# A change to a kernel

A Trainium2 kernel in Tile. Each change is traced through the code before it is run; then its result is given, and at the end why.

## The inputs

From the reference program:

~~~python
D_MODEL = 1024
BATCH = 1
SEQ = 256
DEPTH = 1
N_MEM = 256
CONV_CH = D_MODEL
CONV_WIDTH = 31
N_HEADS = 8
HEAD_DIM = D_MODEL // N_HEADS
ATTN_W = N_HEADS * HEAD_DIM
IDX_HEADS = 8
IDX_DIM = 64
TOPK_MAX = 256
Q_BLOCK = 128
X_HEADS = 4
X_HEAD_DIM = 128
X_W = X_HEADS * X_HEAD_DIM
D_FF = 4 * D_MODEL
EPS = 1e-6
IN_SIZES = (CONV_CH, CONV_CH, ATTN_W, ATTN_W, ATTN_W, IDX_HEADS * IDX_DIM, IDX_DIM, IDX_HEADS, D_MODEL, D_MODEL)
IN_WIDTH = sum(IN_SIZES)
kernel_name = "hybrid_conformer_dsa_gated_block"
_drawn_inputs = setup_inputs
def setup_inputs(seed: int = 0) -> dict:
    key = jax.random.key(seed)
    ks = jax.random.split(key, 24)
    f32 = jnp.float32
    def w(k, shape, fan_in):
        return jax.random.normal(k, shape, f32) * (fan_in ** -0.5)
    def gain(k, shape):
        return 1.0 + 0.02 * jax.random.normal(k, shape, f32)
    def bias(k, shape):
        return 0.02 * jax.random.normal(k, shape, f32)
    return {
        "x": jax.random.normal(ks[0], (BATCH, SEQ, D_MODEL), f32),
        "mem": jax.random.normal(ks[1], (BATCH, N_MEM, D_MODEL), f32),
        "norm_mix_g": gain(ks[2], (DEPTH, D_MODEL)),
        "w_in": w(ks[3], (DEPTH, D_MODEL, IN_WIDTH), D_MODEL),
        "b_gate": bias(ks[4], (DEPTH, 2 * D_MODEL)),
        "conv_w": w(ks[5], (DEPTH, CONV_WIDTH, CONV_CH), CONV_WIDTH),
        "conv_b": bias(ks[6], (DEPTH, CONV_CH)),
        "conv_ln_g": gain(ks[7], (DEPTH, CONV_CH)),
        "conv_ln_b": bias(ks[8], (DEPTH, CONV_CH)),
        "w_conv_out": w(ks[9], (DEPTH, CONV_CH, D_MODEL), CONV_CH),
        "w_attn_out": w(ks[10], (DEPTH, ATTN_W, D_MODEL), ATTN_W),
        "w_mix_out": w(ks[11], (DEPTH, D_MODEL, D_MODEL), D_MODEL),
        "norm_x_g": gain(ks[12], (DEPTH, D_MODEL)),
        "norm_mem_g": gain(ks[13], (DEPTH, D_MODEL)),
        "wx_q": w(ks[14], (DEPTH, D_MODEL, X_W), D_MODEL),
        "wx_kv": w(ks[15], (DEPTH, D_MODEL, 2 * X_W), D_MODEL),
        "wx_o": w(ks[16], (DEPTH, X_W, D_MODEL), X_W),
        "norm_ffn_g": gain(ks[17], (DEPTH, D_MODEL)),
        "w_ff1": w(ks[18], (DEPTH, D_MODEL, D_FF), D_MODEL),
        "w_ff2": w(ks[19], (DEPTH, D_FF, D_MODEL), D_FF),
        "norm_final_g": gain(ks[20], (D_MODEL,)),
    }
def setup_inputs(seed=0):
    import zlib
    import numpy as np
    out = dict(_drawn_inputs(seed))
    spreads = {}
    factors = {'norm_mix_g': 3.263,
     'b_gate': 8.0,
     'conv_b': 3.866,
     'conv_ln_g': 7.228,
     'conv_ln_b': 8.0,
     'norm_x_g': 8.0,
     'norm_mem_g': 8.0,
     'norm_ffn_g': 9.772,
     'norm_final_g': 8.86}
    for name, (base, spread) in spreads.items():
        noise = np.random.default_rng([zlib.crc32(name.encode()), seed]).standard_normal(out[name].shape)
        drawn = base * np.exp(spread * noise) if base else spread * noise
        out[name] = __import__('jax').numpy.asarray(drawn.astype(out[name].dtype))
    for name, factor in factors.items():
        out[name] = (out[name] * factor).astype(out[name].dtype)
    return out
~~~

## The kernel

This version passes the check below.

~~~python
from contextlib import ExitStack
import concourse.bass as bass
import concourse.tile as tile
from concourse import mybir
from concourse.masks import make_identity
from concourse._compat import with_exitstack
F32 = mybir.dt.float32
F32R = mybir.dt.float32r
BF16 = mybir.dt.bfloat16
AF = mybir.ActivationFunctionType
ALU = mybir.AluOpType
AX = mybir.AxisListType
PSUM = bass.MemoryType.PSUM
P = 128
D = 1024
S = 256
KT = D // P
EPS = 1e-6
TAPS = 31
NH = 8
HD = 128
XH = 4
K_TOP = 64
IDX_SCALE = float((8 ** -0.5) * (64 ** -0.5))
ATT_SCALE = float(HD ** -0.5)
NEG_FILL = -1.0e38
NEG_TAKEN = -3.4e38
NEG_BIAS = -1.0e30
STREAM = (
    [("conv", i) for i in range(4)]
    + [("qi", i) for i in range(2)]
    + [("ki", 0)]
    + [("conv", i) for i in range(4, 8)]
    + [("gc", i) for i in range(4)]
    + [("ga", i) for i in range(4)]
    + [("v", i) for i in range(4)]
    + [(n, i) for i in range(4) for n in ("q", "k")]
    + [("xk", i) for i in range(2)]
    + [("ao", i) for i in range(4)]
    + [("co", i) for i in range(4)]
    + [("mix", i) for i in range(4)]
    + [("xq", i) for i in range(2)]
    + [("xv", i) for i in range(2)]
    + [("xo", i) for i in range(2)]
    + [("f1", 0)]
    + [(n, i) for i in range(15) for n, i in (("f1", i + 1), ("f2", i))]
    + [("f2", 15)]
)
INDEX = {c: n for n, c in enumerate(c for c in STREAM if c[0] != "ki")}
NK = 136
N_CHUNK = KT * S
class Counted:
    def __init__(self, engine, price):
        self.engine, self.price, self.total = engine, price, 0.0
    def __getattr__(self, name):
        fn = getattr(self.engine, name)
        def call(*args, **kwargs):
            out = kwargs["out"] if "out" in kwargs else args[0]
            n = 1
            for d in out.shape[1:]:
                n *= d
            self.total += self.price(n, args, kwargs)
            return fn(*args, **kwargs)
        return call
def pe_price(n, args, kwargs):
    return n / 2.4 * (1 if args[1].dtype == F32R else 4) + 3
def dve_price(n, args, kwargs):
    return (n + 70) / 0.96
@with_exitstack
def block_kernel(ctx, tc, x, xt, mem, memt, wst, wki, vecs, convw, out):
    nc = tc.nc
    ctx.enter_context(tc.manual_schedule())
    pe = Counted(nc.tensor, pe_price)
    dve = Counted(nc.vector, dve_price)
    act = nc.scalar.activation
    cst = ctx.enter_context(tc.tile_pool(name="cst", bufs=1))
    big = ctx.enter_context(tc.tile_pool(name="big", bufs=1))
    raws = ctx.enter_context(tc.tile_pool(name="raws", bufs=3))
    highs = ctx.enter_context(tc.tile_pool(name="highs", bufs=3))
    lows = ctx.enter_context(tc.tile_pool(name="lows", bufs=3))
    work = ctx.enter_context(tc.tile_pool(name="work", bufs=2))
    small = ctx.enter_context(tc.tile_pool(name="small", bufs=4))
    psum = ctx.enter_context(tc.tile_pool(name="psum", bufs=2, space=PSUM))
    def t8(name, dt=F32, shape=(P, KT, S)):
        return big.tile(list(shape), dt, tag="t8", bufs=12, name=name)
    def w2(name, dt=F32, shape=(P, 512)):
        return work.tile(list(shape), dt, tag="w2", bufs=8, name=name)
    def bank(tag, bufs, name):
        return psum.tile([P, 512], F32, tag=tag, bufs=bufs, name=name)
    def ps_mm(name):
        return bank("mm", 2, name)
    def ps_acc(name):
        return bank("acc", 4, name)
    def ps_aux(name):
        return bank("aux", 2, name)
    loaded, prepared = {}, {}
    nload = [0]
    split_jobs = []
    low_jobs = []
    def load():
        if nload[0] >= len(STREAM):
            return
        key = STREAM[nload[0]]
        raw = raws.tile([P, N_CHUNK], F32, tag="raw", name=f"raw{nload[0]}")
        hi = highs.tile([P, N_CHUNK], F32R, tag="hi", name=f"hi{nload[0]}")
        lo = lows.tile([P, N_CHUNK], F32R, tag="lo", name=f"lo{nload[0]}")
        n = KT * NK if key[0] == "ki" else N_CHUNK
        src = wki if key[0] == "ki" else wst[INDEX[key]]
        parts = 2 if nload[0] < 2 else 1
        for q in range(parts):
            ns = slice(q * n // parts, (q + 1) * n // parts)
            nc.sync.dma_start(raw[:, ns], src[:, ns])
        nload[0] += 1
        prepared[key] = (hi, lo)
        for q in range(2):
            split_jobs.append((raw, hi, lo, slice(q * n // 2, (q + 1) * n // 2), q))
    def split_high():
        if split_jobs:
            raw, hi, lo, ns, q = split_jobs.pop(0)
            act(hi[:, ns], raw[:, ns], AF.Copy)
            low_jobs.append((raw, hi, lo, ns, q))
    def split_low():
        if low_jobs:
            raw, hi, lo, ns, q = low_jobs.pop(0)
            dve.tensor_tensor(out=lo[:, ns], in0=raw[:, ns], in1=hi[:, ns].bitcast(F32), op=ALU.subtract)
            if q == 1:
                load()
    def weights(kind, i, kt):
        hi, lo = prepared.pop((kind, i))
        n = KT * NK if kind == "ki" else N_CHUNK
        return (
            hi[:, :n].rearrange("p (k n) -> p k n", k=kt),
            lo[:, :n].rearrange("p (k n) -> p k n", k=kt),
        )
    chains, fill = [], []
    def tick():
        split_low()
        split_high()
        for c in list(chains):
            if next(c, "end") == "end":
                chains.remove(c)
        while fill and dve.total < pe.total:
            fill.pop(0)()
        dve.total = max(dve.total, pe.total - 2000)
    def finish(chain):
        while chain in chains:
            tick()
    def start(gen):
        chains.append(gen)
        return gen
    def split(hi, lo, src):
        act(hi, src, AF.Copy)
        dve.tensor_tensor(out=lo, in0=src, in1=hi.bitcast(F32), op=ALU.subtract)
    def mm3(ps, ah, al, bh, bl, start, stop):
        pe.matmul(ps, ah, bh, start=start, stop=False)
        pe.matmul(ps, ah, bl, start=False, stop=False)
        pe.matmul(ps, al, bh, start=False, stop=stop)
    def tile_b(ps, w, ct, x2, nkt=KT):
        cs = slice(ct * P, ct * P + P)
        for kt in range(nkt):
            mm3(ps[:, :S], w[0][:, kt, cs], w[1][:, kt, cs], x2[0][:, kt, :], x2[1][:, kt, :], kt == 0, kt == nkt - 1)
    def form_b(kind, i, x2, after):
        w = weights(kind, i, KT)
        for ct in range(2):
            ps = ps_mm(f"ps_{kind}{i}{ct}")
            tile_b(ps, w, ct, x2)
            after(2 * i + ct, ps[:, :S])
            tick()
    def copy_to(dst):
        return lambda ct, ps: act(dst[:, ct, :], ps, AF.Copy)
    x_rm = t8("x_rm", F32, (P, 2, D))
    for rb in range(2):
        nc.sync.dma_start(x_rm[:, rb, :], x[rb * P : (rb + 1) * P, :])
    vec = cst.tile([P, 80], F32, name="vec")
    nc.gpsimd.dma_start(vec, vecs)
    bgc, bga, cvb, lng, lnb, g_mix, g_mem, g_x, g_ffn, g_out = (vec[:, 8 * j : 8 * j + 8] for j in range(10))
    cw = cst.tile([P, KT, TAPS], F32, name="cw")
    load()
    load()
    load()
    nc.sync.dma_start(cw, convw.rearrange("p (k t) -> p k t", k=KT))
    zero = w2("zero")
    nc.vector.memset(zero, 0.0)
    zero_r = cst.tile([P, 512], F32R, name="zero_r")
    nc.vector.tensor_copy(zero_r, zero)
    ident = cst.tile([P, P], F32, name="ident")
    make_identity(nc, ident)
    half = cst.tile([P, 2], F32, name="half")
    nc.gpsimd.memset(half, -0.5)
    onesd = cst.tile([P, 2], F32, name="onesd")
    nc.gpsimd.memset(onesd, 1.0 / D)
    kiz = cst.tile([P, 2, S], F32, name="kiz")
    nc.gpsimd.memset(kiz, 0.0)
    ps = ps_aux("ps_warm")
    for j in range(16):
        nc.tensor.matmul(ps, zero_r[:, :P], zero_r, start=True, stop=True)
    def power(ms, name):
        rs = small.tile([P, 2], F32, tag="rs", name=f"rs_{name}")
        nc.gpsimd.tensor_tensor(out=rs, in0=ms, in1=half, op=ALU.pow)
        return rs
    def row_square(src, rb, ss):
        junk = w2(f"junk_{src.name if hasattr(src, 'name') else ''}{rb}", BF16, (P, D))
        act(junk, src[:, rb, :], AF.Square, accum_out=ss[:, rb : rb + 1])
    def mean(sums, name):
        ps = ps_aux(f"ps_{name}")
        for rb in range(2):
            pe.matmul(ps[:, 2 * rb : 2 * rb + 2], sums[:, rb * P : rb * P + P], onesd, start=True, stop=True)
        return ps[:, :4].rearrange("p (r t) -> p r t", r=2)[:, :, 0]
    def rsqrt(sums, name):
        ms = small.tile([P, 2], F32, tag="ms", name=f"ms_{name}")
        dve.tensor_scalar(ms, mean(sums, name), EPS, None, ALU.add)
        return power(ms, name)
    def spread(cols, name):
        ps = ps_aux(f"ps_{name}")
        for rb in range(2):
            pe.transpose(ps[:, rb * P : rb * P + P], cols[:, rb : rb + 1].to_broadcast([P, P]), ident)
        return ps[:, :S]
    def scaled_parts(hi, lo, src, gain):
        act(hi, src, AF.Copy, scale=gain)
        dve.scalar_tensor_tensor(out=lo, in0=src, scalar=gain, in1=hi.bitcast(F32), op0=ALU.mult, op1=ALU.subtract)
    n2 = t8("n_h", F32R), t8("n_l", F32R)
    ss = small.tile([P, 2], F32, tag="ss", name="ss_n")
    ptn = [ps_acc(f"pt_n{c}") for c in range(4)]
    for rb in range(2):
        row_square(x_rm, rb, ss)
        ms = small.tile([P, 1], F32, tag="ms1", name=f"ms_n{rb}")
        dve.tensor_scalar(ms, ss[:, rb : rb + 1], 1.0 / D, EPS, ALU.mult, ALU.add)
        rs = small.tile([P, 1], F32, tag="rs1", name=f"rs_n{rb}")
        nc.gpsimd.tensor_tensor(out=rs, in0=ms, in1=half[:, 0:1], op=ALU.pow)
        dve.tensor_scalar(x_rm[:, rb, :], x_rm[:, rb, :], rs[:, 0:1], None, ALU.mult)
        for kt in range(KT):
            pe.transpose(ptn[kt // 2][:, (kt % 2) * S + rb * P : (kt % 2) * S + rb * P + P],
                         x_rm[:, rb, kt * P : kt * P + P], ident)
        if rb == 0:
            split_high()
            split_low()
    for kt in range(KT):
        scaled_parts(n2[0][:, kt, :], n2[1][:, kt, :], ptn[kt // 2][:, (kt % 2) * S : (kt % 2) * S + S],
                     g_mix[:, kt : kt + 1])
        if kt == 3:
            split_high()
            split_low()
    split_high()
    pe.total = dve.total = 0.0
    mem2 = t8("mem_h", F32R), t8("mem_l", F32R)
    rs_m = cst.tile([P, 2], F32, name="rs_m")
    mrb = cst.tile([P, S], F32, name="mrb")
    def memory():
        mem_rm = t8("mem_rm", F32, (P, 2, D))
        mem_t = t8("mem_t")
        nc.sync.dma_start(mem_rm, mem.rearrange("(r p) d -> p r d", p=P))
        nc.sync.dma_start(mem_t, memt)
        yield
        yield
        yield
        ss = small.tile([P, 2], F32, tag="ss", name="ss_m")
        for rb in range(2):
            row_square(mem_rm, rb, ss)
            yield
        dve.tensor_scalar(ss, ss, 1.0 / D, EPS, ALU.mult, ALU.add)
        nc.gpsimd.tensor_tensor(out=rs_m, in0=ss, in1=half, op=ALU.pow)
        yield
        act(mrb, spread(rs_m, "mrb"), AF.Copy)
        for kt in range(KT):
            scaled_parts(mem2[0][:, kt, :], mem2[1][:, kt, :], mem_t[:, kt, :], g_mem[:, kt : kt + 1])
            yield
    u = t8("u")
    acc = t8("acc")
    usum = cst.tile([P, S], F32, tag="sums", bufs=2, name="usum")
    def tap(t, s):
        def go():
            j = TAPS - 1 - s
            if s == 0:
                dve.tensor_scalar(acc[:, t, :], u[:, t, :], cw[:, t, j : j + 1], cvb[:, t : t + 1], ALU.mult, ALU.add)
            else:
                dve.scalar_tensor_tensor(out=acc[:, t, s:], in0=u[:, t, : S - s], scalar=cw[:, t, j : j + 1],
                                         in1=acc[:, t, s:], op0=ALU.mult, op1=ALU.add)
            if s == TAPS - 1 and t > 0:
                nc.gpsimd.tensor_tensor(out=usum, in0=acc[:, 0, :] if t == 1 else usum, in1=acc[:, t, :], op=ALU.add)
        return go
    def conv_in(i):
        w = weights("conv", i, KT)
        psg = ps_mm(f"ps_convg{i}")
        tile_b(psg, w, 1, n2)
        sg = w2(f"sg{i}", F32, (P, S))
        act(sg, psg[:, :S], AF.Sigmoid)
        tick()
        psa = ps_mm(f"ps_conva{i}")
        tile_b(psa, w, 0, n2)
        dve.tensor_tensor(out=u[:, i, :], in0=psa[:, :S], in1=sg, op=ALU.mult)
        for s in range(TAPS):
            fill.append(tap(i, s))
        tick()
    for i in range(4):
        conv_in(i)
        if i == 1:
            start(memory())
    qi_t = t8("qi_t", F32, (P, 4, S))
    for i in range(2):
        form_b("qi", i, n2, copy_to(qi_t))
    wk = weights("ki", 0, KT)
    ps = ps_mm("ps_ki")
    tile_b(ps, wk, 0, n2)
    for j in range(2):
        act(kiz[j * 64 : j * 64 + 64, j, :], ps[j * 64 : j * 64 + 64, :S], AF.Copy)
    tick()
    wi = cst.tile([P, 2, 8], F32, name="wi")
    for rb in range(2):
        ps = ps_aux(f"ps_wi{rb}")
        rows = slice(rb * P, rb * P + P)
        for kt in range(KT):
            mm3(ps[:, :8], n2[0][:, kt, rows], n2[1][:, kt, rows], wk[0][:, kt, P:NK], wk[1][:, kt, P:NK],
                kt == 0, kt == KT - 1)
        dve.tensor_scalar(wi[:, rb, :], ps[:, :8], IDX_SCALE, None, ALU.mult)
    tick()
    bias = [cst.tile([P, P * (qb + 1)], F32, name=f"bias{qb}") for qb in range(2)]
    def causal(t, qb, value):
        tail = t[:, qb * P :]
        nc.gpsimd.affine_select(out=tail, in_=tail, pattern=[[-1, P]], compare_op=ALU.is_ge, fill=value,
                                base=0, channel_multiplier=1)
    def choose(qb, score):
        def turn(r):
            def go():
                m8 = small.tile([P, 8], F32, tag="m8", name=f"m8_{qb}_{r}")
                dve.max(out=m8, in_=score)
                dve.match_replace(out=score, in_to_replace=m8, in_values=score, imm_value=NEG_TAKEN)
            return go
        def mask():
            dve.tensor_scalar(bias[qb], score, -3.3e38, NEG_BIAS, ALU.is_gt, ALU.mult)
            causal(bias[qb], qb, NEG_BIAS)
        return [turn(r) for r in range(K_TOP // 8)] + [mask]
    def index_scores():
        for qb in range(2):
            nk = P * (qb + 1)
            score = cst.tile([P, nk], F32, name=f"score{qb}")
            for hp in range(4):
                ps = ps_acc(f"ps_idx{qb}{hp}").rearrange("p (j n) -> p j n", j=2)
                pe.matmul(ps[:, :, :nk], qi_t[:, hp, qb * P : qb * P + P], kiz[:, :, :nk], start=True, stop=True)
                rl = w2(f"rl{qb}{hp}", F32, (P, 2, S))
                act(rl[:, :, :nk], ps[:, :, :nk], AF.Relu)
                yield
                for j in range(2):
                    h = 2 * hp + j
                    if h == 0:
                        dve.tensor_scalar(score, rl[:, j, :nk], wi[:, qb, 0:1], None, ALU.mult)
                    else:
                        dve.scalar_tensor_tensor(out=score, in0=rl[:, j, :nk], scalar=wi[:, qb, h : h + 1], in1=score,
                                                 op0=ALU.mult, op1=ALU.add)
            causal(score, qb, NEG_FILL)
            yield
            fill[:0] = choose(qb, score)
    start(index_scores())
    for i in range(4, 8):
        conv_in(i)
    gc_t, ga_t = t8("gc_t"), t8("ga_t")
    for kind, dst, b in (("gc", gc_t, bgc), ("ga", ga_t, bga)):
        for i in range(4):
            form_b(kind, i, n2,
                   lambda ct, ps: act(dst[:, ct, :], ps, AF.Sigmoid, bias=b[:, ct : ct + 1]))
    def form_a(kind, hf, x2, dst, scale):
        accs = [ps_acc(f"ps_{kind}{hf}{rb}") for rb in range(2)]
        for kq in range(2):
            wh, wl = weights(kind, 2 * hf + kq, 4)
            for rb in range(2):
                rows = slice(rb * P, rb * P + P)
                for k in range(4):
                    kt = kq * 4 + k
                    mm3(accs[rb], x2[0][:, kt, rows], x2[1][:, kt, rows], wh[:, k, :], wl[:, k, :],
                        kt == 0, kt == KT - 1)
                if kq == 1:
                    act(dst[:, rb, hf * 512 : hf * 512 + 512], accs[rb], AF.Copy, scale=scale[rb])
                tick()
    v_rm = t8("v_rm", F32, (P, 2, D))
    for hf in range(2):
        form_a("v", hf, n2, v_rm, (1.0, 1.0))
    o2 = t8("o_h", F32R), t8("o_l", F32R)
    parts = (slice(0, P), slice(P, 3 * P))
    def head(h, q, k):
        yield
        ps = ps_aux(f"ps_s{h}")
        pe.matmul(ps[:, 0:P], q[:, 0:P], k[:, 0:P], start=True, stop=True)
        pe.matmul(ps[:, P : 3 * P], q[:, P:S], k, start=True, stop=True)
        t = w2(f"att_t{h}", F32, (P, 3 * P))
        mx = small.tile([P, 2], F32, tag="mx", name=f"mx{h}")
        sm = small.tile([P, 2], F32, tag="sm", name=f"sm{h}")
        for qb in range(2):
            dve.tensor_tensor_reduce(out=t[:, parts[qb]], in0=ps[:, parts[qb]], in1=bias[qb], scale=1.0,
                                     scalar=-3.0e38, op0=ALU.add, op1=ALU.max, accum_out=mx[:, qb : qb + 1])
        dve.tensor_scalar(mx, mx, -ATT_SCALE, None, ALU.mult)
        yield
        p = w2(f"att_p{h}", F32, (P, 3 * P))
        for qb in range(2):
            act(p[:, parts[qb]], t[:, parts[qb]], AF.Exp, bias=mx[:, qb : qb + 1], scale=ATT_SCALE,
                accum_out=sm[:, qb : qb + 1])
        yield
        dve.reciprocal(sm, sm)
        for qb in range(2):
            dve.tensor_scalar(p[:, parts[qb]], p[:, parts[qb]], sm[:, qb : qb + 1], None, ALU.mult)
        yield
        pt = ps_aux(f"ps_pt{h}")
        for j in range(3):
            pe.transpose(pt[:, j * P : j * P + P], p[:, j * P : j * P + P], ident)
        ptr = w2(f"ptr{h}", F32, (P, 3 * P))
        act(ptr, pt[:, : 3 * P], AF.Copy)
        yield
        po = ps_acc(f"ps_o{h}")
        hs = slice(h * HD, h * HD + HD)
        pe.matmul(po[:, 0:P], v_rm[:, 0, hs], ptr[:, 0:P], start=True, stop=True)
        pe.matmul(po[:, P:S], v_rm[:, 0, hs], ptr[:, P : 2 * P], start=True, stop=False)
        pe.matmul(po[:, P:S], v_rm[:, 1, hs], ptr[:, 2 * P : 3 * P], start=False, stop=True)
        split(o2[0][:, h, :], o2[1][:, h, :], po[:, :S])
    def qk(name):
        return big.tile([P, 2, S], F32, tag="qk", bufs=4, name=name)
    for i in range(4):
        q, k = qk(f"q{i}"), qk(f"k{i}")
        form_b("q", i, n2, lambda ct, ps: act(q[:, ct % 2, :], ps, AF.Copy))
        def after_k(ct, ps):
            act(k[:, ct % 2, :], ps, AF.Copy)
            start(head(ct, q[:, ct % 2, :], k[:, ct % 2, :]))
        form_b("k", i, n2, after_k)
    kv = t8("kv", F32, (P, 2, XH * S))
    kx = kv[:, 0, :].rearrange("p (h n) -> p h n", h=XH)
    vx = kv[:, 1, :].rearrange("p (r n) -> p r n", r=2)
    for i in range(2):
        form_b("xk", i, mem2,
               lambda ct, ps: dve.tensor_tensor(out=kx[:, ct, :], in0=ps, in1=mrb, op=ALU.mult))
    while chains:
        tick()
    h_t = t8("h_t")
    nc.sync.dma_start(h_t, xt)
    u2 = t8("u_h", F32R), t8("u_l", F32R)
    def layer_norm():
        mu = small.tile([P, 2], F32, tag="mu", name="mu")
        dve.tensor_copy(mu, mean(usum, "mu"))
        mub = spread(mu, "mub").unsqueeze(1).to_broadcast([P, 2, S])
        vs = w2("vs", F32, (P, 2, S))
        for c in range(4):
            cs = slice(2 * c, 2 * c + 2)
            dve.tensor_tensor(out=acc[:, cs, :], in0=acc[:, cs, :], in1=mub, op=ALU.subtract)
            if c == 0:
                act(vs, acc[:, cs, :], AF.Square)
            else:
                sq = w2(f"sq_vr{c}", F32, (P, 2, S))
                act(sq, acc[:, cs, :], AF.Square)
                dve.tensor_tensor(out=vs, in0=vs, in1=sq, op=ALU.add)
            if c % 2 == 1:
                yield
        dve.tensor_tensor(out=vs[:, 0, :], in0=vs[:, 0, :], in1=vs[:, 1, :], op=ALU.add)
        rs = rsqrt(vs[:, 0, :], "vr")
        yield
        rsb = spread(rs, "rsb").unsqueeze(1).to_broadcast([P, 2, S])
        for c in range(4):
            cs = slice(2 * c, 2 * c + 2)
            dve.tensor_tensor(out=acc[:, cs, :], in0=acc[:, cs, :], in1=rsb, op=ALU.mult)
            for t in (2 * c, 2 * c + 1):
                act(acc[:, t, :], acc[:, t, :], AF.Silu, scale=lng[:, t : t + 1], bias=lnb[:, t : t + 1])
            split(u2[0][:, cs, :], u2[1][:, cs, :], acc[:, cs, :])
            if c % 2 == 1:
                yield
    ln = []
    def attn_out(ct, ps):
        dve.tensor_tensor(out=ga_t[:, ct, :], in0=ps, in1=ga_t[:, ct, :], op=ALU.mult)
        if not fill and not ln:
            ln.append(start(layer_norm()))
    for i in range(4):
        form_b("ao", i, o2, attn_out)
    while fill:
        fill.pop(0)()
    if not ln:
        ln.append(start(layer_norm()))
    finish(ln[0])
    m2 = t8("mix_h", F32R), t8("mix_l", F32R)
    def gated(ct, ps):
        dve.tensor_tensor(out=gc_t[:, ct, :], in0=ps, in1=gc_t[:, ct, :], op=ALU.mult)
        dve.tensor_tensor(out=gc_t[:, ct, :], in0=gc_t[:, ct, :], in1=ga_t[:, ct, :], op=ALU.add)
        split(m2[0][:, ct, :], m2[1][:, ct, :], gc_t[:, ct, :])
    for i in range(4):
        form_b("co", i, u2, gated)
    def residual(x2, g, sums):
        def go(ct, ps):
            dve.tensor_tensor(out=h_t[:, ct, :], in0=ps, in1=h_t[:, ct, :], op=ALU.add)
            scaled_parts(x2[0][:, ct, :], x2[1][:, ct, :], h_t[:, ct, :], g[:, ct : ct + 1])
            add_square(sums, ct)
        return go
    def add_square(sums, ct):
        if ct == 0:
            act(sums, h_t[:, ct, :], AF.Square)
        else:
            sq = w2(f"sq{nload[0]}_{ct}", F32, (P, S))
            act(sq, h_t[:, ct, :], AF.Square)
            dve.tensor_tensor(out=sums, in0=sums, in1=sq, op=ALU.add)
    c2 = t8("cx_h", F32R), t8("cx_l", F32R)
    cx_s = cst.tile([P, S], F32, tag="sums", bufs=2, name="cx_s")
    for i in range(4):
        form_b("mix", i, m2, residual(c2, g_x, cx_s))
    sc = small.tile([P, 2], F32, tag="sc", name="sc")
    nsc = small.tile([P, 2], F32, tag="nsc", name="nsc")
    ox2 = t8("ox_h", F32R, (P, XH, S)), t8("ox_l", F32R, (P, XH, S))
    qx = t8("qx", F32, (P, XH, S))
    def cross_scale():
        rs = rsqrt(cx_s, "cx")
        yield
        dve.tensor_scalar(sc, rs, ATT_SCALE, None, ALU.mult)
        dve.tensor_scalar(nsc, rs, -ATT_SCALE, None, ALU.mult)
    def cross_head(h):
        yield
        ps = ps_acc(f"ps_xs{h}").rearrange("p (r n) -> p r n", r=2)
        for rb in range(2):
            pe.matmul(ps[:, rb, :], qx[:, h, rb * P : rb * P + P], kx[:, h, :], start=True, stop=True)
        mx = small.tile([P, 2], F32, tag="mx", name=f"xmx{h}")
        dve.tensor_reduce(out=mx, in_=ps, axis=AX.X, op=ALU.max)
        dve.tensor_tensor(out=mx, in0=mx, in1=nsc, op=ALU.mult)
        sm = small.tile([P, 2], F32, tag="sm", name=f"xsm{h}")
        p = w2(f"xp{h}", F32, (P, 2, S))
        for rb in range(2):
            act(p[:, rb, :], ps[:, rb, :], AF.Exp, bias=mx[:, rb : rb + 1], scale=sc[:, rb : rb + 1],
                accum_out=sm[:, rb : rb + 1])
        yield
        dve.reciprocal(sm, sm)
        for rb in range(2):
            dve.tensor_scalar(p[:, rb, :], p[:, rb, :], sm[:, rb : rb + 1], None, ALU.mult)
        yield
        pt = ps_aux(f"ps_xpt{h}").rearrange("p (k n) -> p k n", k=2)
        for rb in range(2):
            for kb in range(2):
                pe.transpose(pt[:, kb, rb * P : rb * P + P], p[:, rb, kb * P : kb * P + P], ident)
        ptr = w2(f"xptr{h}", F32, (P, 2, S))
        act(ptr, pt, AF.Copy)
        yield
        while not values_ready:
            yield
        po = ps_aux(f"ps_xo{h}")
        for kb in range(2):
            pe.matmul(po[:, :S], vx[:, kb, h * HD : h * HD + HD], ptr[:, kb, :], start=kb == 0, stop=kb == 1)
        split(ox2[0][:, h, :], ox2[1][:, h, :], po[:, :S])
    values_ready = []
    heads = []
    def after_xq(ct, ps):
        act(qx[:, ct, :], ps, AF.Copy)
        heads.append(start(cross_head(ct)))
    start(cross_scale())
    for i in range(2):
        form_b("xq", i, c2, after_xq)
    form_a("xv", 0, mem2, vx, (rs_m[:, 0:1], rs_m[:, 1:2]))
    values_ready.append(True)
    finish(heads[1])
    def open_banks(name):
        banks = [ps_acc(f"ps_{name}{c}") for c in range(4)]
        for b in banks:
            pe.matmul(b, zero_r[:, :P], zero_r, start=True, stop=False)
        return [banks[ct // 2][:, (ct % 2) * S : (ct % 2) * S + S] for ct in range(KT)]
    def form_c(w, dst, x2, ks, last=False, after=None):
        for ct in range(KT):
            cs = slice(ct * P, ct * P + P)
            for k in range(2):
                mm3(dst[ct], w[0][:, k, cs], w[1][:, k, cs], x2[0][:, ks + k, :], x2[1][:, ks + k, :],
                    False, last and k == 1 and ct % 2 == 1)
            if after is not None and ct % 2 == 1:
                after(ct - 1, dst[ct - 1])
                after(ct, dst[ct])
            if ct % 4 == 3:
                tick()
    f2 = t8("ff_h", F32R), t8("ff_l", F32R)
    ff_s = cst.tile([P, S], F32, tag="sums", bufs=2, name="ff_s")
    dst = open_banks("xo")
    form_c(weights("xo", 0, 2), dst, ox2, 0)
    finish(heads[3])
    form_c(weights("xo", 1, 2), dst, ox2, 2, True, residual(f2, g_ffn, ff_s))
    r2b = cst.tile([P, S], F32, name="r2b")
    def ff_scale():
        yield
        rs = rsqrt(ff_s, "ff")
        yield
        r2 = small.tile([P, 2], F32, tag="r2", name="r2")
        dve.tensor_tensor(out=r2, in0=rs, in1=rs, op=ALU.mult)
        yield
        act(r2b, spread(r2, "r2b"), AF.Copy)
    start(ff_scale())
    def ff1(c):
        sh = w2(f"fsh{c}", F32R, (P, 2, S))
        sl = w2(f"fsl{c}", F32R, (P, 2, S))
        def after(ct, ps):
            t = w2(f"ft{ct}", F32, (P, S))
            act(t, ps, AF.Relu)
            dve.tensor_tensor(out=t, in0=t, in1=t, op=ALU.mult)
            split(sh[:, ct % 2, :], sl[:, ct % 2, :], t)
        form_b("f1", c, f2, after)
        return sh, sl
    prev = ff1(0)
    dst = open_banks("ff")
    fin_s = cst.tile([P, S], F32, tag="sums", bufs=2, name="fin_s")
    def last_residual(ct, ps):
        t = w2(f"fin{ct}", F32, (P, S))
        dve.tensor_tensor(out=t, in0=ps, in1=r2b, op=ALU.mult)
        dve.tensor_tensor(out=h_t[:, ct, :], in0=h_t[:, ct, :], in1=t, op=ALU.add)
        add_square(fin_s, ct)
    for c in range(16):
        nxt = ff1(c + 1) if c < 15 else None
        form_c(weights("f2", c, 2), dst, prev, 0, c == 15, last_residual if c == 15 else None)
        prev = nxt
    rb = spread(rsqrt(fin_s, "fin"), "finb")
    for kt in range(KT):
        dve.scalar_tensor_tensor(out=h_t[:, kt, :], in0=h_t[:, kt, :], scalar=g_out[:, kt : kt + 1], in1=rb,
                                 op0=ALU.mult, op1=ALU.mult)
        if kt % 2 == 1:
            nc.sync.dma_start(out[:, kt - 1 : kt + 1, :], h_t[:, kt - 1 : kt + 1, :])
def _stream(np, w):
    w_in = w["w_in"]
    a, g, q, k, v, qi = (w_in[:, o : o + n] for o, n in
                         ((0, D), (D, D), (2 * D, D), (3 * D, D), (4 * D, D), (5 * D, 512)))
    gc, ga = w_in[:, 5704 : 5704 + D], w_in[:, 6728 : 6728 + D]
    def cols(m, i):
        return m[:, i * 256 : i * 256 + 256].reshape(KT, P, 256)
    def quarter(m, i, nkt):
        hf, kq = divmod(i, nkt // 4)
        return m[kq * 512 : kq * 512 + 512, hf * 512 : hf * 512 + 512].reshape(4, P, 512)
    out = np.empty((len(INDEX), P, KT * S), np.float32)
    for (kind, i), n in INDEX.items():
        if kind == "conv":
            c = np.concatenate([a[:, i * P : i * P + P], g[:, i * P : i * P + P]], 1).reshape(KT, P, 256)
        elif kind == "v":
            c = quarter(v, i, 8)
        elif kind == "xv":
            c = quarter(w["wx_kv"][:, 512:], i, 8)
        elif kind == "xo":
            c = w["wx_o"][i * 256 : i * 256 + 256].reshape(2, P, D)
        elif kind == "f2":
            c = w["w_ff2"][i * 256 : i * 256 + 256].reshape(2, P, D)
        else:
            m = {"qi": qi, "q": q, "k": k, "gc": gc, "ga": ga, "ao": w["w_attn_out"], "co": w["w_conv_out"], "mix": w["w_mix_out"],
                 "xk": w["wx_kv"][:, :512], "xq": w["wx_q"], "f1": w["w_ff1"]}[kind]
            c = cols(m, i)
        out[n] = c.transpose(1, 0, 2).reshape(P, KT * S)
    ki, wi = w_in[:, 5632:5696], w_in[:, 5696:5704]
    ki = np.concatenate([ki, ki, wi], 1).reshape(KT, P, NK).transpose(1, 0, 2).reshape(P, KT * NK)
    return out, np.ascontiguousarray(ki)
def kernel(**inputs):
    import numpy as np
    import concourse.bacc as bacc
    from concourse.bass_utils import run_bass_kernel_spmd
    w = {n: np.asarray(a) for n, a in inputs.items()}
    w = {n: (a[0] if n != "norm_final_g" else a) for n, a in w.items()}
    wst, wki = _stream(np, w)
    def cols(v):
        return v.reshape(-1, P).T
    def feature_major(m):
        return np.ascontiguousarray(m.reshape(S, KT, P).transpose(2, 1, 0))
    vecs = np.ascontiguousarray(np.concatenate([cols(w[n]) for n in (
        "b_gate", "conv_b", "conv_ln_g", "conv_ln_b", "norm_mix_g", "norm_mem_g", "norm_x_g", "norm_ffn_g",
        "norm_final_g")], 1))
    convw = np.ascontiguousarray(w["conv_w"].reshape(TAPS, KT, P).transpose(2, 1, 0).reshape(P, KT * TAPS))
    arrays = {"x": np.ascontiguousarray(w["x"]), "xt": feature_major(w["x"]),
              "mem": np.ascontiguousarray(w["mem"]), "memt": feature_major(w["mem"]), "wst": wst, "wki": wki,
              "vecs": vecs, "convw": convw}
    nc = bacc.Bacc("TRN2", target_bir_lowering=False, num_devices=1)
    args = [nc.dram_tensor(f"in_{n}_dram", a.shape, mybir.dt.from_np(a.dtype), kind="ExternalInput").ap()
            for n, a in arrays.items()]
    args.append(nc.dram_tensor("out_0_dram", (P, KT, S), F32, kind="ExternalOutput").ap())
    with tile.TileContext(nc) as tc:
        block_kernel(tc, *args)
    r = run_bass_kernel_spmd(nc, [{f"in_{n}_dram": a for n, a in arrays.items()}], core_ids=[0])
    out = np.asarray(r.results[0]["out_0_dram"])
    return np.ascontiguousarray(out.transpose(2, 1, 0)).reshape(1, S, D)
~~~

## The check

Each version is built for the chip and then run in the instruction-level simulator with its race detector on. The run must end, and the outputs must be finite and agree with the reference within bounds. A version can fail by a data race, a semaphore race, a deadlock, NaN or inf, wrong values, a read of memory that it has not written, or a refusal by the build. The simulator fills memory that was never written with NaN and refuses most reads of bytes that still belong to an earlier tile. Tile gives a tile its slot at its first write; tiles of one tag take their slots in the order in which the code first writes them, while other ready work may be reordered; a deadlock over slots is found when the kernel is built.

## Change 1, to the kernel above

~~~diff
--- before.py
+++ after.py
@@ -47,7 +47,9 @@
     + [("f2", 15)]
 )
 INDEX = {c: n for n, c in enumerate(c for c in STREAM if c[0] != "ki")}
-NK = 136
+BY_DMA = {("gc", i) for i in range(4)} | {("ga", i) for i in range(4)} | {("v", 1), ("v", 3)} | {
+    (n, i) for n in "qk" for i in range(4)}
+NK = 72
 N_CHUNK = KT * S
 class Counted:
     def __init__(self, engine, price):
@@ -65,7 +67,8 @@
 def pe_price(n, args, kwargs):
     return n / 2.4 * (1 if args[1].dtype == F32R else 4) + 3
 def dve_price(n, args, kwargs):
-    return (n + 70) / 0.96
+    pointer = any(isinstance(a, bass.AP) and a.shape[-1] == 1 for a in list(args[2:]) + list(kwargs.values()))
+    return n / 0.96 + (125 if pointer else 70)
 @with_exitstack
 def block_kernel(ctx, tc, x, xt, mem, memt, wst, wki, vecs, convw, out):
     nc = tc.nc
@@ -100,39 +103,58 @@
     def load():
         if nload[0] >= len(STREAM):
             return
-        key = STREAM[nload[0]]
-        raw = raws.tile([P, N_CHUNK], F32, tag="raw", name=f"raw{nload[0]}")
-        hi = highs.tile([P, N_CHUNK], F32R, tag="hi", name=f"hi{nload[0]}")
-        lo = lows.tile([P, N_CHUNK], F32R, tag="lo", name=f"lo{nload[0]}")
+        c = nload[0]
+        nload[0] += 1
+        key = STREAM[c]
+        raw = raws.tile([P, N_CHUNK], F32, tag="raw", name=f"raw{c}")
+        hi = highs.tile([P, N_CHUNK], F32R, tag="hi", name=f"hi{c}")
+        lo = lows.tile([P, N_CHUNK], F32R, tag="lo", name=f"lo{c}")
         n = KT * NK if key[0] == "ki" else N_CHUNK
         src = wki if key[0] == "ki" else wst[INDEX[key]]
-        parts = 2 if nload[0] < 2 else 1
+        parts = 2 if c < 2 else 1
         for q in range(parts):
             ns = slice(q * n // parts, (q + 1) * n // parts)
             nc.sync.dma_start(raw[:, ns], src[:, ns])
-        nload[0] += 1
         prepared[key] = (hi, lo)
-        for q in range(2):
-            split_jobs.append((raw, hi, lo, slice(q * n // 2, (q + 1) * n // 2), q))
+        parts = 1 if key[0] == "ki" else 2
+        if key in BY_DMA:
+            split_jobs.append(lambda: by_dma(key, raw, hi, lo))
+            split_jobs.append(lambda: act(hi, raw, AF.Copy))
+        else:
+            for q in range(parts):
+                ns = slice(q * n // parts, (q + 1) * n // parts)
+                split_jobs.append(lambda ns=ns, last=q == parts - 1: by_vector(key, raw, hi, lo, ns, last))
+    ready = set()
+    def by_dma(key, raw, hi, lo):
+        act(lo, raw, AF.Copy, scale=-1.0)
+        nc.gpsimd.dma_start(lo, raw.bitcast(F32R), accum_op=ALU.add)
+        low_jobs.append(lambda: None)
+        low_jobs.append(lambda: (load(), ready.add(key)))
+    def by_vector(key, raw, hi, lo, ns, last):
+        act(hi[:, ns], raw[:, ns], AF.Copy)
+        def low():
+            dve.tensor_tensor(out=lo[:, ns], in0=raw[:, ns], in1=hi[:, ns].bitcast(F32), op=ALU.subtract)
+            if last:
+                load()
+                ready.add(key)
+        low_jobs.append(low)
     def split_high():
         if split_jobs:
-            raw, hi, lo, ns, q = split_jobs.pop(0)
-            act(hi[:, ns], raw[:, ns], AF.Copy)
-            low_jobs.append((raw, hi, lo, ns, q))
+            split_jobs.pop(0)()
     def split_low():
         if low_jobs:
-            raw, hi, lo, ns, q = low_jobs.pop(0)
-            dve.tensor_tensor(out=lo[:, ns], in0=raw[:, ns], in1=hi[:, ns].bitcast(F32), op=ALU.subtract)
-            if q == 1:
-                load()
+            low_jobs.pop(0)()
     def weights(kind, i, kt):
+        while (kind, i) not in ready:
+            split_high()
+            split_low()
         hi, lo = prepared.pop((kind, i))
         n = KT * NK if kind == "ki" else N_CHUNK
         return (
             hi[:, :n].rearrange("p (k n) -> p k n", k=kt),
             lo[:, :n].rearrange("p (k n) -> p k n", k=kt),
         )
-    chains, fill = [], []
+    chains, fill, turn = [], [], [0]
     def tick():
         split_low()
         split_high()
@@ -140,8 +162,14 @@
             if next(c, "end") == "end":
                 chains.remove(c)
         while fill and dve.total < pe.total:
-            fill.pop(0)()
+            fill_one()
         dve.total = max(dve.total, pe.total - 2000)
+    def fill_one():
+        q = fill[turn[0] % min(2, len(fill))]
+        turn[0] += 1
+        q.pop(0)()
+        if not q:
+            fill.remove(q)
     def finish(chain):
         while chain in chains:
             tick()
@@ -156,7 +184,8 @@
         pe.matmul(ps, ah, bl, start=False, stop=False)
         pe.matmul(ps, al, bh, start=False, stop=stop)
     def tile_b(ps, w, ct, x2, nkt=KT):
-        cs = slice(ct * P, ct * P + P)
+        cs = slice(ct * P, min(ct * P + P, w[0].shape[2]))
+        ps = ps[: cs.stop - cs.start]
         for kt in range(nkt):
             mm3(ps[:, :S], w[0][:, kt, cs], w[1][:, kt, cs], x2[0][:, kt, :], x2[1][:, kt, :], kt == 0, kt == nkt - 1)
     def form_b(kind, i, x2, after):
@@ -267,6 +296,7 @@
     u = t8("u")
     acc = t8("acc")
     usum = cst.tile([P, S], F32, tag="sums", bufs=2, name="usum")
+    done = []
     def tap(t, s):
         def go():
             j = TAPS - 1 - s
@@ -275,8 +305,11 @@
             else:
                 dve.scalar_tensor_tensor(out=acc[:, t, s:], in0=u[:, t, : S - s], scalar=cw[:, t, j : j + 1],
                                          in1=acc[:, t, s:], op0=ALU.mult, op1=ALU.add)
-            if s == TAPS - 1 and t > 0:
-                nc.gpsimd.tensor_tensor(out=usum, in0=acc[:, 0, :] if t == 1 else usum, in1=acc[:, t, :], op=ALU.add)
+            if s == TAPS - 1:
+                done.append(t)
+                if len(done) > 1:
+                    nc.gpsimd.tensor_tensor(out=usum, in0=usum if len(done) > 2 else acc[:, done[0], :],
+                                            in1=acc[:, t, :], op=ALU.add)
         return go
     def conv_in(i):
         w = weights("conv", i, KT)
@@ -288,8 +321,7 @@
         psa = ps_mm(f"ps_conva{i}")
         tile_b(psa, w, 0, n2)
         dve.tensor_tensor(out=u[:, i, :], in0=psa[:, :S], in1=sg, op=ALU.mult)
-        for s in range(TAPS):
-            fill.append(tap(i, s))
+        fill.append([tap(i, s) for s in range(TAPS)])
         tick()
     for i in range(4):
         conv_in(i)
@@ -302,17 +334,15 @@
     ps = ps_mm("ps_ki")
     tile_b(ps, wk, 0, n2)
     for j in range(2):
-        act(kiz[j * 64 : j * 64 + 64, j, :], ps[j * 64 : j * 64 + 64, :S], AF.Copy)
+        act(kiz[j * 64 : j * 64 + 64, j, :], ps[:64, :S], AF.Copy)
+    wi_t = w2("wi_t", F32, (P, S))
+    act(wi_t[64:NK, :], ps[64:NK, :S], AF.Copy, scale=IDX_SCALE)
     tick()
     wi = cst.tile([P, 2, 8], F32, name="wi")
+    ps = ps_aux("ps_wi")
     for rb in range(2):
-        ps = ps_aux(f"ps_wi{rb}")
-        rows = slice(rb * P, rb * P + P)
-        for kt in range(KT):
-            mm3(ps[:, :8], n2[0][:, kt, rows], n2[1][:, kt, rows], wk[0][:, kt, P:NK], wk[1][:, kt, P:NK],
-                kt == 0, kt == KT - 1)
-        dve.tensor_scalar(wi[:, rb, :], ps[:, :8], IDX_SCALE, None, ALU.mult)
-    tick()
+        pe.transpose(ps[:, rb * 8 : rb * 8 + 8], wi_t[64:NK, rb * P : rb * P + P], ident[64:NK, 64:NK])
+    dve.tensor_copy(wi, ps[:, :16].rearrange("p (r h) -> p r h", r=2))
     bias = [cst.tile([P, P * (qb + 1)], F32, name=f"bias{qb}") for qb in range(2)]
     def causal(t, qb, value):
         tail = t[:, qb * P :]
@@ -348,7 +378,7 @@
                                                  op0=ALU.mult, op1=ALU.add)
             causal(score, qb, NEG_FILL)
             yield
-            fill[:0] = choose(qb, score)
+            fill.insert(0, choose(qb, score))
     start(index_scores())
     for i in range(4, 8):
         conv_in(i)
@@ -395,7 +425,7 @@
         yield
         dve.reciprocal(sm, sm)
         for qb in range(2):
-            dve.tensor_scalar(p[:, parts[qb]], p[:, parts[qb]], sm[:, qb : qb + 1], None, ALU.mult)
+            act(p[:, parts[qb]], p[:, parts[qb]], AF.Copy, scale=sm[:, qb : qb + 1])
         yield
         pt = ps_aux(f"ps_pt{h}")
         for j in range(3):
@@ -423,7 +453,7 @@
     vx = kv[:, 1, :].rearrange("p (r n) -> p r n", r=2)
     for i in range(2):
         form_b("xk", i, mem2,
-               lambda ct, ps: dve.tensor_tensor(out=kx[:, ct, :], in0=ps, in1=mrb, op=ALU.mult))
+               copy_to(kx))
     while chains:
         tick()
     h_t = t8("h_t")
@@ -465,7 +495,7 @@
     for i in range(4):
         form_b("ao", i, o2, attn_out)
     while fill:
-        fill.pop(0)()
+        fill_one()
     if not ln:
         ln.append(start(layer_norm()))
     finish(ln[0])
@@ -476,33 +506,45 @@
         split(m2[0][:, ct, :], m2[1][:, ct, :], gc_t[:, ct, :])
     for i in range(4):
         form_b("co", i, u2, gated)
-    def residual(x2, g, sums):
+    def residual(x2, g):
         def go(ct, ps):
             dve.tensor_tensor(out=h_t[:, ct, :], in0=ps, in1=h_t[:, ct, :], op=ALU.add)
             scaled_parts(x2[0][:, ct, :], x2[1][:, ct, :], h_t[:, ct, :], g[:, ct : ct + 1])
-            add_square(sums, ct)
         return go
-    def add_square(sums, ct):
-        if ct == 0:
-            act(sums, h_t[:, ct, :], AF.Square)
+    def add_square(sums, cts, name):
+        src = h_t[:, cts : cts + 2, :]
+        if cts == 0:
+            act(sums, src, AF.Square)
         else:
-            sq = w2(f"sq{nload[0]}_{ct}", F32, (P, S))
-            act(sq, h_t[:, ct, :], AF.Square)
+            sq = w2(f"sq_{name}{cts}", F32, (P, 2, S))
+            act(sq, src, AF.Square)
             dve.tensor_tensor(out=sums, in0=sums, in1=sq, op=ALU.add)
+    def add_squares(name):
+        sums = w2(f"sums_{name}", F32, (P, 2, S))
+        for cts in range(0, KT, 2):
+            add_square(sums, cts, name)
+            if cts == 2 and name == "cx":
+                yield
+        dve.tensor_tensor(out=sums[:, 0, :], in0=sums[:, 0, :], in1=sums[:, 1, :], op=ALU.add)
+        squares[name] = rsqrt(sums[:, 0, :], name)
+    squares = {}
+    dve.tensor_tensor(out=kx, in0=kx, in1=mrb.unsqueeze(1).to_broadcast([P, XH, S]), op=ALU.mult)
     c2 = t8("cx_h", F32R), t8("cx_l", F32R)
-    cx_s = cst.tile([P, S], F32, tag="sums", bufs=2, name="cx_s")
     for i in range(4):
-        form_b("mix", i, m2, residual(c2, g_x, cx_s))
+        form_b("mix", i, m2, residual(c2, g_x))
     sc = small.tile([P, 2], F32, tag="sc", name="sc")
     nsc = small.tile([P, 2], F32, tag="nsc", name="nsc")
     ox2 = t8("ox_h", F32R, (P, XH, S)), t8("ox_l", F32R, (P, XH, S))
     qx = t8("qx", F32, (P, XH, S))
     def cross_scale():
-        rs = rsqrt(cx_s, "cx")
-        yield
+        yield from add_squares("cx")
+        yield
+        rs = squares["cx"]
         dve.tensor_scalar(sc, rs, ATT_SCALE, None, ALU.mult)
         dve.tensor_scalar(nsc, rs, -ATT_SCALE, None, ALU.mult)
     def cross_head(h):
+        yield
+        yield
         yield
         ps = ps_acc(f"ps_xs{h}").rearrange("p (r n) -> p r n", r=2)
         for rb in range(2):
@@ -544,10 +586,12 @@
     form_a("xv", 0, mem2, vx, (rs_m[:, 0:1], rs_m[:, 1:2]))
     values_ready.append(True)
     finish(heads[1])
+    banks_of = {}
     def open_banks(name):
         banks = [ps_acc(f"ps_{name}{c}") for c in range(4)]
         for b in banks:
             pe.matmul(b, zero_r[:, :P], zero_r, start=True, stop=False)
+        banks_of.update({ct: banks[ct // 2].rearrange("p (j n) -> p j n", j=2) for ct in range(KT)})
         return [banks[ct // 2][:, (ct % 2) * S : (ct % 2) * S + S] for ct in range(KT)]
     def form_c(w, dst, x2, ks, last=False, after=None):
         for ct in range(KT):
@@ -561,49 +605,62 @@
             if ct % 4 == 3:
                 tick()
     f2 = t8("ff_h", F32R), t8("ff_l", F32R)
-    ff_s = cst.tile([P, S], F32, tag="sums", bufs=2, name="ff_s")
     dst = open_banks("xo")
     form_c(weights("xo", 0, 2), dst, ox2, 0)
     finish(heads[3])
-    form_c(weights("xo", 1, 2), dst, ox2, 2, True, residual(f2, g_ffn, ff_s))
+    form_c(weights("xo", 1, 2), dst, ox2, 2, True, residual(f2, g_ffn))
     r2b = cst.tile([P, S], F32, name="r2b")
     def ff_scale():
-        yield
-        rs = rsqrt(ff_s, "ff")
-        yield
+        yield from add_squares("ff")
+        yield
+        rs = squares["ff"]
         r2 = small.tile([P, 2], F32, tag="r2", name="r2")
         dve.tensor_tensor(out=r2, in0=rs, in1=rs, op=ALU.mult)
-        yield
         act(r2b, spread(r2, "r2b"), AF.Copy)
+        scaled.append(True)
+    scaled = []
     start(ff_scale())
+    def activation(ps, ct, sh, sl):
+        t = w2(f"ft{ct}", F32, (P, S))
+        act(t, ps, AF.Relu)
+        yield
+        while not scaled:
+            yield
+        t2 = w2(f"ft2{ct}", F32, (P, S))
+        dve.tensor_tensor(out=t2, in0=t, in1=r2b, op=ALU.mult)
+        dve.tensor_tensor(out=t, in0=t2, in1=t, op=ALU.mult)
+        split(sh, sl, t)
     def ff1(c):
         sh = w2(f"fsh{c}", F32R, (P, 2, S))
         sl = w2(f"fsl{c}", F32R, (P, 2, S))
-        def after(ct, ps):
-            t = w2(f"ft{ct}", F32, (P, S))
-            act(t, ps, AF.Relu)
-            dve.tensor_tensor(out=t, in0=t, in1=t, op=ALU.mult)
-            split(sh[:, ct % 2, :], sl[:, ct % 2, :], t)
-        form_b("f1", c, f2, after)
-        return sh, sl
+        jobs = []
+        form_b("f1", c, f2, lambda ct, ps: jobs.append(
+            start(activation(ps, ct, sh[:, ct % 2, :], sl[:, ct % 2, :]))))
+        return sh, sl, jobs
     prev = ff1(0)
     dst = open_banks("ff")
-    fin_s = cst.tile([P, S], F32, tag="sums", bufs=2, name="fin_s")
+    fin_s = t8("fin_s", F32, (P, 2, S))
+    hg = t8("hg")
     def last_residual(ct, ps):
-        t = w2(f"fin{ct}", F32, (P, S))
-        dve.tensor_tensor(out=t, in0=ps, in1=r2b, op=ALU.mult)
-        dve.tensor_tensor(out=h_t[:, ct, :], in0=h_t[:, ct, :], in1=t, op=ALU.add)
-        add_square(fin_s, ct)
+        if ct % 2 == 0:
+            return
+        cs = slice(ct - 1, ct + 1)
+        dve.tensor_tensor(out=h_t[:, cs, :], in0=banks_of[ct], in1=h_t[:, cs, :], op=ALU.add)
+        add_square(fin_s, ct - 1, "fin")
+        for t in (ct - 1, ct):
+            act(hg[:, t, :], h_t[:, t, :], AF.Copy, scale=g_out[:, t : t + 1])
     for c in range(16):
         nxt = ff1(c + 1) if c < 15 else None
+        for job in prev[2]:
+            finish(job)
         form_c(weights("f2", c, 2), dst, prev, 0, c == 15, last_residual if c == 15 else None)
         prev = nxt
-    rb = spread(rsqrt(fin_s, "fin"), "finb")
-    for kt in range(KT):
-        dve.scalar_tensor_tensor(out=h_t[:, kt, :], in0=h_t[:, kt, :], scalar=g_out[:, kt : kt + 1], in1=rb,
-                                 op0=ALU.mult, op1=ALU.mult)
-        if kt % 2 == 1:
-            nc.sync.dma_start(out[:, kt - 1 : kt + 1, :], h_t[:, kt - 1 : kt + 1, :])
+    dve.tensor_tensor(out=fin_s[:, 0, :], in0=fin_s[:, 0, :], in1=fin_s[:, 1, :], op=ALU.add)
+    rb = spread(rsqrt(fin_s[:, 0, :], "fin"), "finb").unsqueeze(1).to_broadcast([P, 2, S])
+    for c in range(4):
+        cs = slice(2 * c, 2 * c + 2)
+        dve.tensor_tensor(out=hg[:, cs, :], in0=hg[:, cs, :], in1=rb, op=ALU.mult)
+        nc.sync.dma_start(out[:, cs, :], hg[:, cs, :])
 def _stream(np, w):
     w_in = w["w_in"]
     a, g, q, k, v, qi = (w_in[:, o : o + n] for o, n in
@@ -632,7 +689,7 @@
             c = cols(m, i)
         out[n] = c.transpose(1, 0, 2).reshape(P, KT * S)
     ki, wi = w_in[:, 5632:5696], w_in[:, 5696:5704]
-    ki = np.concatenate([ki, ki, wi], 1).reshape(KT, P, NK).transpose(1, 0, 2).reshape(P, KT * NK)
+    ki = np.concatenate([ki, wi], 1).reshape(KT, P, NK).transpose(1, 0, 2).reshape(P, KT * NK)
     return out, np.ascontiguousarray(ki)
 def kernel(**inputs):
     import numpy as np
~~~

### Trace

1. Hunks in order.
 - Constants: `BY_DMA` names 18 chunks (gc, ga, v1, v3, q, k). `NK` goes 136 to 72.
 - `dve_price`: pointer scalars cost 125.
 - `load`/`split_*`/`weights`: jobs become closures. `by_dma` forms lo by ACT plus an accumulating DMA; `ready` gates `weights`.
 - `fill` becomes a list of queues, alternated by `turn`. `tile_b` trims to the weight width.
 - `tap`: usum order comes from `done`. ki/wi: partition shift, `wi_t` in w2, two transposes into one aux bank.
 - Head scaling moves to ACT; kx is scaled later by one DVE op.
 - Squares move into `add_squares` (w2), with changed yields in cross_scale and cross_head.
 - ff1 becomes generators scaled by `r2b`; the tail uses `banks_of`, `fin_s`, `hg` (t8).
 - Host: ki is stored once.

2. Do the closures in `load` bind the right chunk? `key, raw, hi, lo` are locals of one call, and `ns` and `last` are defaults. `parts` is rebound, but `last=q == parts - 1` is evaluated at once. `ready` is defined before the first `load()` call. Binding is sound.

3. Can `ready.add(key)` run before `act(hi, raw, AF.Copy)` is emitted? `by_dma` pushes two low jobs on its first high job. The prologue gives 3 highs and 2 lows, so at entry to conv0 high leads by one. A tick is low, then high: low item 3, high item 4; next tick low item 4, which is the load/ready item, after high item 4. In `weights` the order is high, low: with an empty low queue this gives by_dma, None, hi, load. If the loop exits because an older chunk finished, both low items remain and the next tick pops None before hi is emitted. The ready item always follows hi.

4. Do ticks stay matched to jobs? Each chunk has 2 jobs and 2 ticks; ki now has `parts = 1` and one tick, because the tick after wi was removed. Entry to ki: 3 highs ahead (ki, conv4, conv4); after its tick, 3 ahead of conv4. The lead stays 3 through xk.

5. Can running ahead block ACT on a hi slot? Three slots: chunk c+3 needs chunk c's matmuls. At lead 3 the second tick of chunk c only reaches c+2's first half. `while chains: tick()`: head 7 needs six nexts, one from its own form_b tick and four from xk, so one extra tick; lead 4. The danger is `finish(ln[0])`: if the layer norm started at ao ct 6 or 7, tick 3 would emit co3's hi copy, wait for co0, and put Silu behind it. When does `fill` empty? PE before ao: conv 42.1k, qi 10.5k, ki 2.6k, index 5.1k, gates 42.1k, v 20.8k, qk 42.1k, heads 15.6k, xk 10.5k, about 192k. DVE: lo splits about 33.6k, taps 8 × 11.66k = 93.3k, memory 3.2k, conv gating 2.7k, index and choose 11.3k, heads 9k, about 153k. Fill therefore empties before ao, `layer_norm` starts at ct 0, and its six nexts fit the eight ao ticks. No extra tick arises there.

6. Later extras: head h gets its first next at tick h+1 of xq. With three leading yields, scores come at next 4; xq and xv supply eight ticks, and `finish(heads[1])` takes one. Lead 5: the second tick of chunk c emits c+3's first half, but only after all of c's matmuls are emitted. ff jobs finish before `finish(job)` is called on them, so they add none.

7. Is the accumulating DMA ordered and legal? `act(lo, raw, AF.Copy, scale=-1.0)` writes -round(raw); `nc.gpsimd.dma_start(lo, raw.bitcast(F32R), accum_op=ALU.add)` adds raw, giving raw - hi. The Trainium skill's DMA page ties accumulate and casts to the GpSimd queue, which is the queue used, and says a float32r source is read as float32, so the low bits survive the read. It also warns that other accesses of the same bytes must wait. ACT's write, the DMA and PE's reads are all tile accesses, so Tile emits those waits, and raw's next load waits for the DMA. How rounding and accumulation combine into a float32r destination the skill does not say; that remains a modest risk.

8. Do biases exist before heads? The index chain inserts its second choose queue at its 11th tick, in gc1. Twelve chunks, about 62k of PE, precede head 0, and the 18 items alternate with taps within that. `fill.remove(q)` removes an empty list; all others are non-empty. Both biases are written first.

9. `tap`: `done` at length 2 uses `acc[:, done[0], :]`, whose last tap is emitted; from length 3 it uses usum. Every column is added once.

10. ki: `w[0].shape[2]` is 72, so ps rows 0–71 are written. `kiz[64:128, 1]` comes from ps rows 0–63, both starts on quadrant boundaries; the other halves keep the memset. `wi_t[64:72]` is written from ps[64:72], and only those rows are read. The transpose has K=8 at partition 64 with `ident[64:NK, 64:NK]`, a true 8×8 identity; outputs are columns 0–7 and 8–15. The start partition 64 is an allowed row tile. The host's order [ki, wi] matches.

11. Is kx scaled once? `copy_to(kx)` writes it raw; the product with mrb follows co, before any cross head. mrb dates from memory(). Correct.

12. Are sc and nsc written before use? cross_scale is first in `chains`: next 1 squares 0 and 2, next 2 the rest and rsqrt, next 3 sc and nsc at tick 3. Head 0 reads them at tick 4. h_t is complete after mix and unchanged until xo.

13. PSUM acc in that window: first writes are xs0, xv acc0, xs1, acc1, xs2, xs3. xs2 reuses xs0, released by Exp. xs3 is emitted at tick 7, after acc0's evacuation. No slot cycle.

14. ff: tick 1 runs ff_scale's squares, then Relu for ct0; tick 2 writes r2b and sets `scaled` before activation 0 resumes, since chain order is start order. `t2 = t*r2b`, `t = t2*t` gives relu² · rs², so the direct residual is right. w2: fsh/fsl of two chunks (4), plus ft and ft2, at most 8 live. Should ft of c+1 have to wait for fsh of c, form_c(c) needs nothing behind that Relu. `finish(job)` precedes form_c, so both halves are written.

15. Tail: `banks_of` is overwritten by open_banks("ff"); at odd ct both halves of the bank are complete. `fin_s` is written whole at cts 0; hg is written per tile before the final product, with rb the one PSUM operand. By then mix, cx and ox tiles are dead, so two t8 slots exist.

16. Weighing: no certain fault was found. The riskiest new access is the accumulate into `lo`, closed by the GpSimd queue and Tile's waits on the tile; its float32r rounding is the open point, with a build refusal or lost low parts as the alternatives. The forecast is a pass.

Verdict before the run: it passes the check (chance of passing: 75 in 100).

### Result

The version passed the check.

## Why change 1 passed

A near version read memory that it had not written, or went out of bounds:

~~~text
RuntimeError: Attempt to read data for sbuf tensor lo7_473 (id: 60) accessed memory that's potentially conflicting with
  - lo4_261 (line 111, id: 46)
~~~

From that version to this one:

~~~diff
--- before.py
+++ after.py
@@ -117,21 +117,25 @@
             nc.sync.dma_start(raw[:, ns], src[:, ns])
         prepared[key] = (hi, lo)
+        parts = 1 if key[0] == "ki" else 2
         if key in BY_DMA:
-            split_jobs.append(lambda: by_dma(raw, hi, lo))
+            split_jobs.append(lambda: by_dma(key, raw, hi, lo))
             split_jobs.append(lambda: act(hi, raw, AF.Copy))
         else:
-            for q in range(2):
-                split_jobs.append(lambda ns=slice(q * n // 2, (q + 1) * n // 2), q=q: by_vector(raw, hi, lo, ns, q))
-    def by_dma(raw, hi, lo):
+            for q in range(parts):
+                ns = slice(q * n // parts, (q + 1) * n // parts)
+                split_jobs.append(lambda ns=ns, last=q == parts - 1: by_vector(key, raw, hi, lo, ns, last))
+    ready = set()
+    def by_dma(key, raw, hi, lo):
         act(lo, raw, AF.Copy, scale=-1.0)
         nc.gpsimd.dma_start(lo, raw.bitcast(F32R), accum_op=ALU.add)
         low_jobs.append(lambda: None)
-        low_jobs.append(load)
-    def by_vector(raw, hi, lo, ns, q):
+        low_jobs.append(lambda: (load(), ready.add(key)))
+    def by_vector(key, raw, hi, lo, ns, last):
         act(hi[:, ns], raw[:, ns], AF.Copy)
         def low():
             dve.tensor_tensor(out=lo[:, ns], in0=raw[:, ns], in1=hi[:, ns].bitcast(F32), op=ALU.subtract)
-            if q == 1:
+            if last:
                 load()
+                ready.add(key)
         low_jobs.append(low)
     def split_high():
@@ -142,4 +146,7 @@
             low_jobs.pop(0)()
     def weights(kind, i, kt):
+        while (kind, i) not in ready:
+            split_high()
+            split_low()
         hi, lo = prepared.pop((kind, i))
         n = KT * NK if kind == "ki" else N_CHUNK
~~~

`weights` hands PE the hi/lo slices, so conv4's lo writes must be emitted before its matmuls. In STREAM order conv0–3 are 0–3, qi 4–5, ki 6, conv4 7. The prologue issues 3 highs and 2 lows and each tick one more of each, so ordinary chunk c is entered with 2c+2 lows done: zero slack. ki now has one tick, giving 15 lows at conv4.

`parts = 1 if key[0] == "ki" else 2` makes the jobs through conv4 12 + 1 + 2 = 15, an exact fit. `while (kind, i) not in ready:` also forces out missing jobs before PE reads.

The near version gave ki two halves, so 16 lows were needed; the diff leaves ki's section unchanged, so its ki also had one tick, only 15 lows were done, and conv4's second lo half was missing; its `weights` had no loop. The message fits: `lo7` is conv4's, and with three slots it takes `lo4`'s, whose bytes were still there. The message does not name the half; by the count it is the second. The deciding rule, from the stated check and the message: most reads of bytes still belonging to an earlier tile are refused, this read of `lo7` among them. Each guard alone: not run.

On a chip. No chip run of this version is shown, and a pass in the simulator leaves that open.

The trace in hindsight. The forecast was right. Step 4 decided it: "ki now has `parts = 1` and one tick, because the tick after wi was removed" is the balance the near version broke. It counted only the lead of highs; the lows, with zero slack, are what the message concerns, and the `weights` loop was noted as a gate in step 1 and examined for closure order in step 3, but not weighed against a shortfall of lows. Step 16 ranked the accumulating DMA as riskiest instead. The pass settles, in the simulator only, step 7's doubt about rounding and accumulation into float32r `lo`.

To carry over. When a change removes a pipeline tick or resizes one chunk in hand-scheduled staging, recount producer jobs against ticks up to the next consumer, and look for a guard that emits the missing writes before the read.
